# A change to a kernel

A Trainium2 kernel in raw Bass. Each change is traced through the code before it is run; then its result is given, and at the end why.

## The inputs

From the reference program:

~~~python
D_MODEL = 1024
BATCH = 1
SEQ = 512
DEPTH = 2
CTX_LEN = 256
GRID_W = 64
Q_BLOCK = 128
ROPE_THETA = 10000.0
EPS = 1e-6
HEAD_DIM = 64
N_BRANCH = 4
BRANCH_WIDTH = 4 * HEAD_DIM
MLA_HEADS = 4
MLA_Q_LORA = 192
MLA_KV_LORA = 128
MLA_NOPE = 64
MLA_ROPE = 32
MLA_V = 64
MLA_QK = MLA_NOPE + MLA_ROPE
NA_HEADS = 4
NA_ROWS = 8
NA_COLS = 16
DIFF_HEADS = 4
DIFF_DIM = 32
GQA_HEADS = 4
GQA_KV_HEADS = 2
D_FF = 4 * D_MODEL
SPLIT_SIZES = (MLA_Q_LORA, MLA_KV_LORA, MLA_ROPE,
               3 * NA_HEADS * HEAD_DIM,
               3 * DIFF_HEADS * 2 * DIFF_DIM,
               (GQA_HEADS + 2 * GQA_KV_HEADS) * HEAD_DIM,
               N_BRANCH * D_MODEL)
IN_COLS = sum(SPLIT_SIZES)
kernel_name = 'hybrid_gated_branch_dit_block'
_drawn_inputs = setup_inputs
def setup_inputs(seed: int = 0) -> dict:
    key = jax.random.key(seed)
    k = jax.random.split(key, 31)
    L, D = DEPTH, D_MODEL
    def nrm(i, shape, scale):
        return scale * jax.random.normal(k[i], shape, jnp.float32)
    def gain(i, shape):
        return 1.0 + nrm(i, shape, 0.1)
    return {
        'x': nrm(0, (BATCH, SEQ, D), 1.0),
        'c': nrm(1, (BATCH, D), 1.0),
        'ctx': nrm(2, (BATCH, CTX_LEN, D), 1.0),
        'c_ctx': nrm(3, (D,), 1.0),
        'w_ada': nrm(4, (L, D, 6 * D), 0.5 * D ** -0.5),
        'b_ada': nrm(5, (L, 6 * D), 0.02),
        'g_norm1': gain(6, (L, D)),
        'g_norm2': gain(7, (L, D)),
        'w_in': nrm(8, (L, D, IN_COLS), D ** -0.5),
        'g_mla_qa': gain(9, (L, MLA_Q_LORA)),
        'w_mla_uq': nrm(10, (L, MLA_Q_LORA, MLA_HEADS * MLA_QK), MLA_Q_LORA ** -0.5),
        'g_mla_kva': gain(11, (L, MLA_KV_LORA)),
        'w_mla_ukv': nrm(12, (L, MLA_KV_LORA, MLA_HEADS * (MLA_NOPE + MLA_V)), MLA_KV_LORA ** -0.5),
        'g_mla_q': gain(13, (L, MLA_QK)),
        'g_mla_k': gain(14, (L, MLA_QK)),
        'g_na_q': gain(15, (L, HEAD_DIM)),
        'g_na_k': gain(16, (L, HEAD_DIM)),
        'na_rpb': nrm(17, (L, NA_HEADS, 2 * NA_ROWS - 1, 2 * NA_COLS - 1), 0.02),
        'g_diff_q': gain(18, (L, DIFF_DIM)),
        'g_diff_k': gain(19, (L, DIFF_DIM)),
        'diff_lq1': nrm(20, (L, DIFF_DIM), 0.1),
        'diff_lk1': nrm(21, (L, DIFF_DIM), 0.1),
        'diff_lq2': nrm(22, (L, DIFF_DIM), 0.1),
        'diff_lk2': nrm(23, (L, DIFF_DIM), 0.1),
        'g_diff_sub': gain(24, (L, 2 * DIFF_DIM)),
        'g_gqa_q': gain(25, (L, HEAD_DIM)),
        'g_gqa_k': gain(26, (L, HEAD_DIM)),
        'w_branch': nrm(27, (L, N_BRANCH, BRANCH_WIDTH, D), BRANCH_WIDTH ** -0.5),
        'w_out': nrm(28, (L, D, D), D ** -0.5),
        'w_up': nrm(29, (L, D, D_FF), D ** -0.5),
        'w_down': nrm(30, (L, D_FF, D), D_FF ** -0.5),
    }
def setup_inputs(seed=0):
    import zlib
    import numpy as np
    out = dict(_drawn_inputs(seed))
    spreads = {}
    factors = {'g_norm1': 3.587,
     'g_mla_qa': 8.0,
     'g_mla_kva': 8.0,
     'g_mla_q': 8.0,
     'g_mla_k': 8.0,
     'g_na_q': 8.0,
     'g_na_k': 8.0,
     'na_rpb': 8.0,
     'g_diff_q': 8.0,
     'g_diff_k': 8.0,
     'diff_lq1': 8.0,
     'diff_lk1': 8.0,
     'diff_lq2': 8.0,
     'diff_lk2': 8.0,
     'g_diff_sub': 3.187,
     'g_gqa_q': 8.0,
     'g_gqa_k': 8.0}
    for name, (base, spread) in spreads.items():
        noise = np.random.default_rng([zlib.crc32(name.encode()), seed]).standard_normal(out[name].shape)
        drawn = base * np.exp(spread * noise) if base else spread * noise
        out[name] = __import__('jax').numpy.asarray(drawn.astype(out[name].dtype))
    for name, factor in factors.items():
        out[name] = (out[name] * factor).astype(out[name].dtype)
    return out
~~~

## The kernel

This version passes the check below. Parts that the changes do not touch are left out, as marked.

~~~python
import math
from contextlib import ExitStack
import numpy as np
import concourse.bass as bass
from concourse import mybir
D, DEPTH, S, C = 1024, 2, 512, 256
T = S + C
P = 128
KT = D // P
GW, GR = 64, S // 64
HD, NH = 64, 4
QL, KVL, RD, NOPE, QK = 192, 128, 32, 64, 96
# ... lines 13 to 16 left out
NT, NTL = T // P, S // P
# ... lines 18 to 25 stand in the diff
SLOTS = 4
WMAX = 10 * P
ADA0 = 16
ADAN = 48
names = [("qa", 192), ("kva", 128), ("mq", 96), ("mk", 96), ("nq", 64), ("nk", 64), ("dq", 32),
         ("dk", 32), ("sub", 64), ("gq", 64), ("gk", 64), ("lq1", 32), ("lk1", 32), ("lq2", 32), ("lk2", 32)]
GO, _o = {}, 0
for _n, _w in names:
    GO[_n] = (_o, _w)
# ... lines 35 to 41 left out
def program(nc, a, out):
# ... lines 43 to 45 left out
    with ctx:
        sem = lambda name: ctx.enter_context(nc.semaphore(name))
        persistent = lambda name, shape, dt=f32: ctx.enter_context(nc.sbuf_tensor(name, shape, dt))
        x_sb = persistent("x_sb", [P, KT, T])
        w_hi = persistent("w_hi", [P, SLOTS, WMAX], f32r)
# ... lines 51 to 56 stand in the diff
        eps_sb = persistent("eps_sb", [P, 1])
        c_sb = persistent("c_sb", [P, KT, 2])
        csig = persistent("csig", [P, KT, 2])
        csilu = persistent("csilu", [P, KT, 2])
        b_sb = persistent("b_sb", [P, DEPTH, ADAN])
        gn_sb = persistent("gn_sb", [P, DEPTH, 2, KT])
        mod = persistent("mod", [P, DEPTH, ADAN, 2])
        nscale = persistent("nscale", [P, DEPTH, 2, KT, 2])
# ... lines 65 to 70 stand in the diff
        rinv = persistent("rinv", [P, 8, 2])
        KB = 1024
        Z_END = NT * ZC * 4
        F1 = Z_END
        Y0 = F1 + 2 * KT * T * 4
        A0 = (nc.sbuf_usable_end - (Y0 + 25 * KB)) // 64 * 64
        assert nc.sbuf_base <= A0
        at = lambda name, off, shape, dt=f32: nc.alloc_sbuf_tensor_at(name, shape, dt, offset=A0 + off)
        z = at("z", 0, [P, NT, ZC])
# ... lines 80 to 85 stand in the diff
        n_b = at("n_b", Y0 + 6 * KB, [P, 2, T])
        r_sb = at("r_sb", Y0, [P, 2, T])
        q_sb = at("q_sb", Y0 + 6 * KB, [P, 2, T])
        tmp_z = [at("tmp_z0", Y0, [P, NT, 256]), at("tmp_z1", Y0 + 6 * KB, [P, NT, 256])]
        ss_z = at("ss_z", Y0 + 12 * KB, [P, 256])
        ukv_sb = at("ukv_sb", Y0 + 13 * KB, [P, 512])
        uq_sb = at("uq_sb", Y0 + 15 * KB, [P, 2, 384])
# ... lines 93 to 102 stand in the diff
        dtmp = at("dtmp", A_ + 6 * KB, [P, NT, 256])
        QT = at("QT", A_, [P, 2, T])
# ... lines 105 to 113 left out
        ps = ctx.enter_context(nc.psum_tensor("ps", [P, 8, 512], f32))
        flat = ps[:, :, :].rearrange("p b c -> p (b c)")
        ada_ps = ps[:, 7, :]
        const_in = sem("const_in")
        late_in = sem("late_in")
        na_in = sem("na_in")
        w_in = [sem("w_in0"), sem("w_in1")]
# ... lines 121 to 127 stand in the diff
        act_step, dve_step = sem("act_step"), sem("dve_step")
        sq_ready, ssq_done = sem("sq_ready"), sem("ssq_done")
        std_ready, normed, modded, h_ready = sem("std_ready"), sem("normed"), sem("modded"), sem("h_ready")
        z_prod, z_copied = sem("z_prod"), sem("z_copied")
        ss_ready, rt_ready = sem("ss_ready"), sem("rt_ready")
        piece_t, piece_c = sem("piece_t"), sem("piece_c")
# ... lines 134 to 138 left out
        ot_ready, ot_hi, ot_lo = sem("ot_ready"), sem("ot_hi"), sem("ot_lo")
        bank_free = sem("bank_free")
        sig_ready = sem("sig_ready")
        y_hi, y_ready = sem("y_hi"), sem("y_ready")
        a_hi, a_ready = sem("a_hi"), sem("a_ready")
# ... lines 144 to 163 stand in the diff
            b0 = off
            for p in PREP:
# ... lines 166 to 191 left out
            return (na_tiles(t) if b == "na" else list(range(NTL))) + list(range(NTL, NT))
# ... lines 193 to 227 left out
        NSTEP = NP4 + NO + NM
        up_list = lambda l: [("q", t) for t in range(ntq(l))] + [("kv", t) for t in range(NT)]
# ... lines 230 to 235 stand in the diff
        PH = {"pe": pe_phase, "act": act_phase, "dve": dve_phase}
        def barrier(eng, me):
            eng.drain().then_inc(PH[me], 1)
            phase[me] += 1
            for other in PH:
# ... lines 241 to 255 stand in the diff
                sp.dma_start(w_raw[:, k, 0:width], src).then_inc(w_in[k], 16)
            for l in range(DEPTH):
                c0 = CH0(l)
# ... lines 259 to 271 left out
            sp.wait_ge(dve_phase, LAST_PHASE)
            sp.dma_start(out, x_sb[:, :, 0:S]).then_inc(out_done, 16)
# ... lines 274 to 279 stand in the diff
                                        w_hi[:, k, 0:width].bitcast(f32), ALU.subtract).then_inc(w_ready, 1)
            for l in range(DEPTH):
# ... lines 282 to 289 stand in the diff
                for j in range(NO):
                    low(c0 + j, KT * P, j % SLOTS)
# ... lines 292 to 295 left out
        def residual(l, part, m, sg, p):
            for i, (t0, tn) in enumerate(sg):
                ins = nc.vector.scalar_tensor_tensor(
                    x_sb[:, m, t0:t0 + tn], ps[:, 3 * p + 2 * i, 0:tn], mod[:, l, part * KT + m, i:i + 1],
                    x_sb[:, m, t0:t0 + tn], ALU.mult, ALU.add)
            ins.then_inc(bank_free, 1)
        @block.scalar
        def _(act):
            chain = [0]
            def link(ins):
                chain[0] += 1
                ins.then_inc(act_step, 1)
                act.wait_ge(act_step, chain[0])
# ... lines 309 to 313 left out
            def norm(l, which, dst, sg, fresh):
# ... lines 315 to 327 left out
                for kt in range(KT):
# ... lines 329 to 331 left out
                    for v, (t0, tn) in enumerate(sg):
# ... lines 333 to 337 left out
                        link(ins)
# ... lines 339 to 348 stand in the diff
                for dst, src in ((small, a["small"][l:l + 1, :].to_broadcast([P, SM])), (rope_sb, a["rope"]),
# ... lines 350 to 377 stand in the diff
                barrier(act, "act")
                act.wait_ge(ss_ready, l * (NB + 1) + NB + 1)
# ... lines 380 to 386 stand in the diff
                    barrier(act, "act")
# ... lines 388 to 438 left out
                with act.Fori(0, KT) as m:
                    for bb in range(4):
                        act.wait_ge(w_used, m * 4 + (cb + bb + 1))
                        p = bb % 2
                        for i, (t0, tn) in enumerate(sg):
                            ins = nc.scalar.activation(sig[:, p, t0:t0 + tn],
# ... lines 445 to 453 stand in the diff
                    nc.scalar.activation(act0[:, 0, kt, 0:tt], y_sb[:, kt, 0:tt], ACT.Copy).then_inc(y_hi, 1)
                cb += NP4
# ... lines 456 to 460 left out
                def quarter(q, last):
                    for j in range(16):
                        c = q * 16 + (cb + j)
                        act.wait_ge(w_used, c + 1)
                        if j < 8:
# ... lines 466 to 471 left out
                            nc.scalar.activation(act0[:, 0, j, 0:tt], r_sb[:, p, 0:tt], ACT.Square).then_inc(a_hi, 1)
                        if not last:
                            high(c + 4, KT * P, j % SLOTS)
                        elif j < 12:
# ... lines 476 to 484 stand in the diff
                barrier(act, "act")
        @block.vector
        def _(dve):
            chain = [0]
            def link(ins):
                chain[0] += 1
# ... lines 491 to 496 stand in the diff
            def take_scale(l, which):
# ... lines 498 to 501 left out
            def norm(l, which, dst, sg, fresh):
# ... lines 503 to 513 left out
                for kt in range(KT):
# ... lines 515 to 517 left out
                    tt_op(dst[:, 1, kt, 0:tt], n_a[:, kt % 2, 0:tt], dst[:, 0, kt, 0:tt].bitcast(f32),
                          ALU.subtract).then_inc(h_ready, 1)
                norm_no["dve"] += 1
            def sums(src, c0, heads, d, nt, tmp, ss):
                v = src[:, 0:nt, c0:c0 + heads * d]
                w = tmp[:, 0:nt, 0:heads * d]
# ... lines 524 to 560 stand in the diff
                nc.vector.memset(row_mask[64 * i:64 * i + 64, i:i + 1], 1.0)
            for i in range(4):
                nc.vector.memset(row_mask[32 * i:32 * i + 32, 2 + i:3 + i], 1.0)
            ins = nc.vector.memset(eps_sb[:], EPS)
# ... lines 565 to 572 stand in the diff
            barrier(dve, "dve")
            for l in range(DEPTH):
                sg, c0 = segs(l), CH0(l)
                lam_init = 0.8 - 0.6 * math.exp(-0.3 * l)
                norm(l, 0, act1, both, True)
                dve.wait_ge(late_in, 16 * 4 * (l + 1))
                for k in range(NB):
# ... lines 580 to 582 left out
                    for p in group:
# ... lines 584 to 586 left out
                        if p is group[-1]:
                            ins.then_inc(ss_ready, 1)
                        else:
                            link(ins)
                    dve.wait_ge(rt_ready, l * (NB + 1) + k + 1)
                    for p in group:
# ... lines 593 to 601 stand in the diff
                    ins = nc.vector.tensor_reduce(lam_t[:, i:i + 1], lam_p[:, i, :], AX.X, ALU.add)
                ins.then_inc(lam_s, 1)
# ... lines 604 to 613 left out
                for i in range(len(up_list(l))):
# ... lines 615 to 619 left out
                    else:
# ... lines 621 to 624 left out
                        nc.vector.tensor_copy(mlav[:, t, :], ps[:, bank, 256:512]).then_inc(up_copied, 1)
                dve.wait_ge(up_copied, up_base(l) + len(up_list(l)))
# ... lines 627 to 640 stand in the diff
                        dve.wait_ge(piece_t, pb + i + 1)
# ... lines 642 to 711 left out
                    if b == "diff1":
                        dve.wait_ge(o_done, ub + len(us))
# ... lines 714 to 720 stand in the diff
                    tn = ntq(l) * P
                    src = flat[:, (i % 3) * 1024:(i % 3) * 1024 + tn]
                    tt_op(act1[:, 1, i, 0:tn], src, act1[:, 0, i, 0:tn].bitcast(f32), ALU.subtract).then_inc(ot_lo, 1)
# ... lines 724 to 726 left out
                with dve.Fori(0, KT) as m:
                    for bb in range(4):
# ... lines 729 to 734 left out
                        tt = sg[-1][0] + sg[-1][1]
                        if bb:
                            ins.then_inc(gated, 1)
                            dve.wait_ge(gated, m * 3 + (l * 24 + bb))
# ... lines 739 to 746 stand in the diff
                fb += NP4
                for kt in range(KT):
                    dve.wait_ge(y_hi, l * KT + kt + 1)
                    tt_op(act0[:, 1, kt, 0:tt], y_sb[:, kt, 0:tt], act0[:, 0, kt, 0:tt].bitcast(f32),
                          ALU.subtract).then_inc(y_ready, 1)
                for j in range(NO):
                    dve.wait_ge(w_used, c0 + NZ + NP4 + j + 1)
                    residual(l, 2, j, sg, j % 2)
                fb += NO
                barrier(dve, "dve")
# ... lines 757 to 776 stand in the diff
                barrier(dve, "dve")
        @block.tensor
        def _(pe):
            mm, tr = nc.tensor.matmul, nc.tensor.transpose
# ... lines 781 to 790 left out
            def chunk_products(outs, slot, kts, act_t, act_kt, sg, before=None):
                for i, kt in enumerate(kts):
                    if before:
                        before(i)
                    for n, (w, h) in enumerate(((w_hi, 0), (w_hi, 1), (w_lo, 0))):
                        for o, (t0, tn) in zip(outs, sg):
# ... lines 797 to 839 stand in the diff
                    if i >= 2:
# ... lines 841 to 846 left out
                for i, (kind, t) in enumerate(up_list(l)):
# ... lines 848 to 853 left out
                    else:
                        ins = mm(ps[:, bank, :], cT[:, 2, t * P:t * P + P], ukv_sb[:], start=True, stop=True)
                    ins.then_inc(up_done, 1)
# ... lines 857 to 862 stand in the diff
                        for t in range(n):
# ... lines 864 to 915 left out
                for i in range(8):
# ... lines 917 to 921 left out
                        ins = tr(flat[:, c_:c_ + P], z[:, t, c_in:c_in + P], ident[:])
# ... lines 923 to 940 stand in the diff
                    p = j % 2
                    pe.wait_ge(w_ready, cb + j + 1)
                    pe.wait_ge(bank_free, fb + j - 1)
                    def y_rows(kt):
                        pe.wait_ge(y_ready, l * KT + kt + 1)
                    chunk_products([ps[:, 3 * p, :], ps[:, 3 * p + 2, :]], j % SLOTS, range(8), act0, 0, sg,
                                   y_rows if j == 0 else None).then_inc(w_used, 1)
# ... lines 948 to 966 stand in the diff
# ... lines 967 to 982 left out
    o = np.cumsum([0, QL, KVL, RD, 768, 768, 512]).tolist()
# ... lines 984 to 991 stand in the diff
    up = tiles(np.asarray(w_up), P).reshape(L, 4, 8, P, KT * P)
    down = np.asarray(w_down).reshape(L, 4, KT, P, KT, P).transpose(0, 1, 4, 3, 2, 5).reshape(L, 4, 8, P, KT * P)
    arrays["w_ada"] = tiles(np.asarray(w_ada), P).reshape(L * ADAN, P, KT * P)
# ... lines 995 to 1008 left out
    for rot in (HD, RD):
# ... lines 1010 to 1032 left out
    ins = {"in_" + k: v for k, v in arrays.items()}
# ... lines 1034 to 1037 left out
~~~

## The check

Each version is built for the chip and then run in the instruction-level simulator with its race detector on. The run must end, and the outputs must be finite and agree with the reference within bounds. A version can fail by a data race, a semaphore race, a deadlock, NaN or inf, wrong values, a read of memory that it has not written, or a refusal by the build. The simulator fills memory that was never written with NaN and refuses most reads of bytes that still belong to an earlier tile.

## Change 1, to the kernel above

~~~diff
--- before.py
+++ after.py
@@ -18,8 +18,8 @@
 ZG = 480
 NKVG, NQG = 3, 2
 ZC = ZG * (NKVG + NQG)
-CKV, KR, NAK, NAV, DK, DV, GK, GV, CQ, NAQ, DQ, GQ = np.cumsum(
-    [0, 128, 32, 256, 256, 256, 256, 128, 128, 192, 256, 256]).tolist()
+CQ, NAQ, DQ, GQ, CKV, KR, NAK, NAV, DK, DV, GK, GV = np.cumsum(
+    [0, 192, 256, 256, 256, 128, 32, 256, 256, 256, 256, 128]).tolist()
 MLO = NAK
 NZ, NP4, NO, NM = 20, 32, 8, 64
 NCH = NZ + NP4 + NO + NM
@@ -51,6 +51,7 @@
         w_lo = persistent("w_lo", [P, SLOTS, WMAX], f32r)
         w_raw = persistent("w_raw", [P, 2, WMAX])
         ada_w = persistent("ada_w", [P, 2, KT * P])
+        ada_acc = persistent("ada_acc", [P, 2, 2 * P])
         rstd = persistent("rstd", [P, T])
         ident = persistent("ident", [P, P])
         ones = persistent("ones", [P, P])
@@ -65,6 +66,7 @@
         neglam = persistent("neglam", [P, 1])
         lam_t = persistent("lam_t", [P, 4])
         lam_p = persistent("lam_p", [P, 2, DD])
+        ss_m = persistent("ss_m", [P, 48])
         row_mask = persistent("row_mask", [P, 6])
         nmax = persistent("nmax", [P, 8, 2, 2])
         rsum = persistent("rsum", [P, 8, 2, 2])
@@ -80,6 +82,7 @@
         act0 = at("act0", 0, [P, 2, KT, T], f32r)
         act1 = at("act1", F1, [P, 2, KT, T], f32r)
         ada_init = at("ada_init", 0, [P, ADA0, KT * P])
+        ada_acc0 = at("ada_acc0", Y0, [P, 2, KT * P])
         sig = at("sig", 48 * KB, [P, 2, T])
         y_sb = at("y_sb", Y0, [P, KT, T])
         n_a = at("n_a", Y0, [P, 2, T])
@@ -93,10 +96,8 @@
         rope_sb = at("rope_sb", Y0 + 18 * KB, [P, NTL, 192])
         small = at("small", Y0 + 21 * KB, [P, SM])
         A_ = F1
-        mtmp = [at("mtmp0", A_, [P, NT, 384]), None]
+        mtmp = at("mtmp", A_, [P, NT, 384])
         cT = at("cT", A_ + 9 * KB, [P, 3, T])
-        ss_m = at("ss_m", A_ + 18 * KB, [P, 64])
-        mtmp[1] = at("mtmp1", A_ + 19 * KB, [P, NTL, 128])
         mlaq = at("mlaq", A_ + 24 * KB, [P, NT, 384])
         mlak = at("mlak", A_ + 33 * KB, [P, NT, 384])
         mlav = at("mlav", A_ + 42 * KB, [P, NT, 256])
@@ -121,7 +122,10 @@
         w_rounded = sem("w_rounded")
         w_ready = sem("w_ready")
         w_used = sem("w_used")
-        ada_first = sem("ada_first")
+        x_in = sem("x_in")
+        ada_first = [sem(f"ada_first{j}") for j in range(4)]
+        ada_step = sem("ada_step")
+        ada_summed = sem("ada_summed")
         ada_in = [sem("ada_in0"), sem("ada_in1")]
         ada_used = sem("ada_used")
         pe_phase, act_phase, dve_phase = sem("pe_phase"), sem("act_phase"), sem("dve_phase")
@@ -144,20 +148,20 @@
         c_sig, c_ready, lam_e = sem("c_sig"), sem("c_ready"), sem("lam_e")
         ss_ready_d, rt_d = sem("ss_ready_d"), sem("rt_d")
         relu_ready, gated = sem("relu_ready"), sem("gated")
-        mla_prepared, lam_s = sem("mla_prepared"), sem("lam_s")
+        mla_rt, mla_prepared, lam_s, pool_step = sem("mla_rt"), sem("mla_prepared"), sem("lam_s"), sem("pool_step")
         out_done = sem("out_done")
         block = ctx.enter_context(nc.Block())
         segs = lambda l: [(0, S), (S, C)] if l == 0 else [(0, S)]
         both = [(0, S), (S, C)]
         ntq = lambda l: NT if l == 0 else NTL
-        zt = lambda l, g: NT if g < NKVG else ntq(l)
+        zt = lambda l, g: NT if g >= NQG else ntq(l)
         zbase = lambda l, g: sum(zt(k, j) for k in range(l) for j in range(5)) + sum(zt(l, j) for j in range(g))
-        PREP = [("ckv", CKV, 1, 128, "kva", False, 0, 0), ("nak", NAK, 4, 64, "nk", False, 0, 0),
-                ("dk", DK, 8, 32, "dk", False, 32, 1), ("gk", GK, 2, 64, "gk", False, 64, 2),
-                ("cq", CQ, 1, 192, "qa", True, 0, 3), ("naq", NAQ, 4, 64, "nq", True, 0, 3),
-                ("dq", DQ, 8, 32, "dq", True, 32, 3), ("gq", GQ, 4, 64, "gq", True, 64, 3)]
-        NB = 4
-        ready_group = [0, 1, 2, 4]
+        PREP = [("cq", CQ, 1, 192, "qa", True, 0, 0), ("naq", NAQ, 4, 64, "nq", True, 0, 0),
+                ("dq", DQ, 8, 32, "dq", True, 32, 0), ("gq", GQ, 4, 64, "gq", True, 64, 0),
+                ("ckv", CKV, 1, 128, "kva", False, 0, 1), ("nak", NAK, 4, 64, "nk", False, 0, 1),
+                ("dk", DK, 8, 32, "dk", False, 32, 1), ("gk", GK, 2, 64, "gk", False, 64, 2)]
+        NB = 3
+        ready_group = [1, 3, 4]
         ss_off, off = {}, 0
         batch_span = []
         for k in range(NB):
@@ -230,6 +234,7 @@
         up_base = lambda l: sum(len(up_list(k)) for k in range(l))
         h_base = lambda l: l * 3 * KT
         std_seen = lambda l: 2 + 4 * l
+        ADA_STEPS = (2, 4, 6, 10, 12, 14)
         LAST_PHASE = 1 + (4 + 2 * len(BR) + 2) * DEPTH
         phase = {"pe": 0, "act": 0, "dve": 0}
         norm_no, norm_f = {"act": 0, "dve": 0}, {"act": 0, "dve": 0, "pe": 0}
@@ -241,15 +246,33 @@
                 if other != me:
                     eng.wait_ge(PH[other], phase[me])
         CH0 = lambda l: l * NCH
+        def scale_rows(e, link, src, c0, heads, d, nt, ss, g):
+            v = src[:, 0:nt, c0:c0 + heads * d].rearrange("p t (h d) -> p t h d", d=d)
+            link(e.tensor_tensor(v, v, ss.unsqueeze(3).to_broadcast([P, nt, heads, d]), ALU.mult))
+            o, w = GO[g]
+            gb = small[:, o:o + w].unsqueeze(1).unsqueeze(1).to_broadcast([P, nt, heads, d])
+            link(e.tensor_tensor(v, v, gb, ALU.mult))
+        def rope(e, link, src, c0, heads, stride, d, tab, tmp):
+            n, s0 = d // 4, c0 - (stride - d)
+            v = src[:, 0:NTL, s0:s0 + heads * stride].rearrange("p t (h s) -> p t h s", s=stride)[:, :, :, stride - d:stride]
+            w = tmp.rearrange("p t (h d) -> p t h d", d=d)
+            for q in range(4):
+                o = q ^ 1
+                sin = rope_sb[:, :, tab + d + q * n:tab + d + (q + 1) * n].unsqueeze(2).to_broadcast([P, NTL, heads, n])
+                ins = e.tensor_tensor(w[:, :, :, q * n:(q + 1) * n], v[:, :, :, o * n:(o + 1) * n], sin, ALU.mult)
+            link(ins)
+            cos = rope_sb[:, :, tab:tab + d].unsqueeze(2).to_broadcast([P, NTL, heads, d])
+            link(e.tensor_tensor(v, v, cos, ALU.mult))
+            link(e.tensor_tensor(v, v, w, ALU.add))
         @block.sync
         def _(sp):
             for dst, src in ((c_sb, a["cT"]), (b_sb, a["b_ada"]), (gn_sb, a["gn"]), (ident, a["ident"])):
                 sp.dma_start(dst[:], src).then_inc(const_in, 16)
-            for j in range(2):
-                n = ADA0 // 2
+            for j in (0, 2, 1, 3):
+                n = ADA0 // 4
                 sp.dma_start(ada_init[:, j * n:(j + 1) * n, :],
-                             a["w_ada"][j * n:(j + 1) * n].rearrange("j p n -> p j n")).then_inc(ada_first, 16)
-            sp.dma_start(x_sb[:], a["xT"]).then_inc(const_in, 16)
+                             a["w_ada"][j * n:(j + 1) * n].rearrange("j p n -> p j n")).then_inc(ada_first[j], 16)
+            sp.dma_start(x_sb[:], a["xT"]).then_inc(x_in, 16)
             def load(c, src, width, k):
                 if not isinstance(c, int) or c >= 2:
                     sp.wait_ge(w_ready, c - 1)
@@ -274,6 +297,11 @@
             sp.wait_ge(out_done, 16)
         @block.gpsimd
         def _(pool):
+            chain = [0]
+            def link(ins):
+                chain[0] += 1
+                ins.then_inc(pool_step, 1)
+                pool.wait_ge(pool_step, chain[0])
             def low(c, width, k):
                 pool.wait_ge(w_rounded, c + 1)
                 nc.gpsimd.tensor_tensor(w_lo[:, k, 0:width], w_raw[:, k % 2, 0:width],
@@ -282,8 +310,17 @@
                 c0 = CH0(l)
                 for j in range(NZ):
                     low(c0 + j, 2 * ZG, j % SLOTS)
+                for b in range(4):
+                    low(c0 + NZ + b, WMAX, b)
+                pool.wait_ge(mla_rt, l + 1)
+                nq = ntq(l)
+                rot = z[:, 0:NTL, CKV:CKV + P]
+                for src, ss, nt, g in ((mlaq, ss_m[:, 0:4 * nq], nq, "mq"), (mlak, ss_m[:, 24:48], NT, "mk")):
+                    scale_rows(nc.gpsimd, link, src, 0, NH, QK, nt, ss.rearrange("p (t h) -> p t h", h=NH), g)
+                    rope(nc.gpsimd, link, src, NOPE, NH, QK, RD, 128, rot)
+                pool.drain().then_inc(mla_prepared, 1)
                 c0 += NZ
-                with pool.Fori(0, KT) as m:
+                with pool.Fori(1, KT) as m:
                     for b in range(4):
                         low(m * 4 + (c0 + b), WMAX, b)
                 c0 += NP4
@@ -339,10 +376,11 @@
                     tt = sg[-1][0] + sg[-1][1]
                     nc.scalar.activation(dst[:, 0, kt, 0:tt], n_a[:, kt % 2, 0:tt], ACT.Copy).then_inc(modded, 1)
                 norm_no["act"] += 1
-            act.wait_ge(const_in, 16 * 5)
+            act.wait_ge(const_in, 16 * 4)
             nc.scalar.activation(csig[:], c_sb[:], ACT.Sigmoid).then_inc(c_sig, 1)
             for c in range(SLOTS):
                 high(c, 2 * ZG, c, first=True)
+            act.wait_ge(x_in, 16)
             barrier(act, "act")
             for l in range(DEPTH):
                 sg, c0 = segs(l), CH0(l)
@@ -350,28 +388,27 @@
                                  (uq_sb, a["uq"][l]), (ukv_sb, a["ukv"][l])):
                     act.dma_start(dst[:], src).then_inc(late_in, 16)
                 norm(l, 0, act1, both, True)
+                def roots(k):
+                    act.wait_ge(ss_ready, l * (NB + 1) + k + 1)
+                    for p in (p for p in PREP if p[7] == k):
+                        s0 = ss_off[p[0]]
+                        s1 = s0 + (ntq(l) if p[5] else NT) * p[2]
+                        ins = nc.scalar.activation(ss_z[:, s0:s1], ss_z[:, s0:s1], ACT.Sqrt)
+                    ins.then_inc(rt_ready, 1)
                 for g in range(5):
                     n = zt(l, g)
                     for tt in range(n):
-                        if tt == n - 1:
+                        if tt == 3 and g in (2, 4):
+                            roots(g // 2 - 1)
+                        if tt == n - 2:
                             for i in range(4):
                                 cc = 4 * g + 4 + i
                                 high(c0 + cc, 2 * ZG if cc < NZ else WMAX, cc % SLOTS)
-                        act.wait_ge(z_prod, zbase(l, g) + tt + 1)
-                        nc.scalar.activation(z[:, tt, g * ZG:(g + 1) * ZG], ps[:, (zbase(l, g) + tt) % 2, 0:ZG],
+                        k = zbase(l, g) + tt
+                        act.wait_ge(z_prod, k + 1)
+                        nc.scalar.activation(z[:, tt, g * ZG:(g + 1) * ZG], ps[:, k % 4, 0:ZG],
                                              ACT.Copy).then_inc(z_copied, 1)
-                    if g in (1, 2, 3):
-                        k = g - 1
-                        act.wait_ge(ss_ready, l * (NB + 1) + k + 1)
-                        s0, s1 = batch_span[k]
-                        nc.scalar.activation(ss_z[:, s0:s1], ss_z[:, s0:s1], ACT.Sqrt).then_inc(rt_ready, 1)
-                k = 3
-                act.wait_ge(ss_ready, l * (NB + 1) + k + 1)
-                for i, p in enumerate([p for p in PREP if p[7] == 3]):
-                    s0 = ss_off[p[0]]
-                    s1 = s0 + ntq(l) * p[2]
-                    ins = nc.scalar.activation(ss_z[:, s0:s1], ss_z[:, s0:s1], ACT.Sqrt)
-                ins.then_inc(rt_ready, 1)
+                roots(2)
                 act.wait_ge(lam_s, l + 1)
                 nc.scalar.activation(lam_t[:, 2:4], lam_t[:, 0:2], ACT.Exp).then_inc(lam_e, 1)
                 barrier(act, "act")
@@ -380,7 +417,7 @@
                 for s0, s1 in ((0, 4 * ntq(l)), (24, 48)):
                     ins = nc.scalar.activation(ss_m[:, s0:s1], ss_m[:, s0:s1], ACT.Sqrt)
                 ins.then_inc(rt_ready, 1)
-                act.wait_ge(mla_prepared, l + 1)
+                act.wait_ge(mla_rt, l + 1)
                 act.dma_start(na_T[:], a["na_rows"][l].rearrange("h p n -> p h n")).then_inc(na_in, 16)
                 act.dma_start(na_mask[:], a["na_mask"]).then_inc(na_in, 16)
                 for b in BR:
@@ -445,9 +482,10 @@
                                                        ps[:, 3 * p, 0:tn] if i == 0 else ps[:, 3 * p + 2, 0:tn], ACT.Sigmoid)
                         ins.then_inc(sig_ready, 1)
                         high(m * 4 + (cb + bb + 4), WMAX, bb)
-                        if ada_on:
-                            act.wait_ge(ada_used, m * 4 + (bb + 1))
-                            act.dma_start(ada_w[:, bb % 2, :], a["w_ada"][m * 4 + (ADA0 + bb + 2)]).then_inc(ada_in[bb % 2], 16)
+                        if ada_on and bb % 2 == 1:
+                            act.wait_ge(ada_summed, m * 2 + (2 + bb // 2 + 1))
+                            for i in range(2):
+                                act.dma_start(ada_w[:, i, :], a["w_ada"][m * 4 + (ADA0 + bb + 1 + i)]).then_inc(ada_in[i], 16)
                 barrier(act, "act")
                 tt = sg[-1][0] + sg[-1][1]
                 for kt in range(KT):
@@ -476,9 +514,11 @@
                             high(c + 4, KT * P, j % SLOTS)
                         elif l + 1 < DEPTH:
                             high(c + 4, 2 * ZG, j % SLOTS)
-                        if ada_on and j < 12 and not (last and j >= 10):
-                            act.wait_ge(ada_used, q * 12 + (NP4 + j + 1))
-                            act.dma_start(ada_w[:, j % 2, :], a["w_ada"][q * 12 + (ADAN + j + 2)]).then_inc(ada_in[j % 2], 16)
+                        if ada_on and j in ADA_STEPS and not (last and j == ADA_STEPS[-1]):
+                            n = ADA_STEPS.index(j)
+                            act.wait_ge(ada_summed, q * 6 + (2 + NP4 // 2 + n + 1))
+                            for i in range(2):
+                                act.dma_start(ada_w[:, i, :], a["w_ada"][q * 12 + (ADAN + 2 * n + 2 + i)]).then_inc(ada_in[i], 16)
                 with act.Fori(0, 3) as q:
                     quarter(q, False)
                 quarter(3, True)
@@ -491,6 +531,17 @@
                 ins.then_inc(dve_step, 1)
                 dve.wait_ge(dve_step, chain[0])
             tt_op = nc.vector.tensor_tensor
+            def row_products(w, acc, n, count):
+                for kt in range(KT):
+                    for v in range(2):
+                        o = acc[:, v, :].rearrange("p (n c) -> p n c", c=P)
+                        wk = w[:, 0:n, kt * P:(kt + 1) * P]
+                        if kt == 0:
+                            ins = nc.vector.tensor_scalar(o, wk, csilu[:, kt, v:v + 1], None, ALU.mult)
+                        else:
+                            dve.wait_ge(ada_step, count + (2 * kt + v - 1))
+                            ins = nc.vector.scalar_tensor_tensor(o, wk, csilu[:, kt, v:v + 1], o, ALU.mult, ALU.add)
+                        ins.then_inc(ada_summed if (kt, v) == (KT - 1, 1) else ada_step, 1)
             def take_mod(l, j0, j1):
                 src = ada_ps[:, l * 2 * ADAN + 2 * j0:l * 2 * ADAN + 2 * j1].rearrange("p (j v) -> p j v", v=2)
                 link(tt_op(mod[:, l, j0:j1, :], src, b_sb[:, l, j0:j1].unsqueeze(2).to_broadcast([P, j1 - j0, 2]), ALU.add))
@@ -524,37 +575,10 @@
                 link(tt_op(w, v, v, ALU.mult))
                 link(nc.vector.tensor_reduce(ss, w.rearrange("p t (h d) -> p t h d", d=d), AX.X, ALU.add))
                 return nc.vector.tensor_scalar(ss, ss, 1.0 / d, EPS, ALU.mult, ALU.add)
-            def scale_rows(src, c0, heads, d, nt, ss, g, mul):
+            def inverse(ss, mul):
                 link(nc.vector.reciprocal(ss, ss))
-                for t in range(nt):
-                    v = src[:, t, c0:c0 + heads * d].rearrange("p (h d) -> p h d", d=d)
-                    ins = tt_op(v, v, ss[:, t, :].unsqueeze(2).to_broadcast([P, heads, d]), ALU.mult)
-                link(ins)
-                o, w = GO[g]
-                for t in range(nt):
-                    v = src[:, t, c0:c0 + heads * d].rearrange("p (h d) -> p h d", d=d)
-                    gb = small[:, o:o + w].unsqueeze(1).to_broadcast([P, heads, d])
-                    if mul == 1.0:
-                        ins = tt_op(v, v, gb, ALU.mult)
-                    else:
-                        ins = nc.vector.scalar_tensor_tensor(v, v, mul, gb, ALU.mult, ALU.mult)
-                link(ins)
-            def rope(src, c0, heads, stride, d, tab, tmp):
-                n = d // 4
-                for t in range(NTL):
-                    s0 = c0 - (stride - d)
-                    v = src[:, t, s0:s0 + heads * stride].rearrange("p (h s) -> p h s", s=stride)[:, :, stride - d:stride]
-                    w = tmp[:, t, 0:heads * d].rearrange("p (h d) -> p h d", d=d)
-                    cos = rope_sb[:, t, tab:tab + d].unsqueeze(1).to_broadcast([P, heads, d])
-                    sin = rope_sb[:, t, tab + d:tab + 2 * d]
-                    for q in range(4):
-                        o = q ^ 1
-                        ins = tt_op(w[:, :, q * n:(q + 1) * n], v[:, :, o * n:(o + 1) * n],
-                                    sin[:, q * n:(q + 1) * n].unsqueeze(1).to_broadcast([P, heads, n]), ALU.mult)
-                    link(ins)
-                    link(tt_op(v, v, cos, ALU.mult))
-                    ins = tt_op(v, v, w, ALU.add)
-                link(ins)
+                if mul != 1.0:
+                    link(nc.vector.tensor_scalar(ss, ss, mul, None, ALU.mult))
             nc.vector.memset(ones[:], 1.0)
             link(nc.vector.memset(row_mask[:], 0.0))
             for i in range(2):
@@ -565,8 +589,12 @@
             link(ins)
             dve.drain().then_inc(bank_free, 2)
             dve.wait_ge(c_sig, 1)
-            dve.wait_ge(const_in, 16 * 5)
+            dve.wait_ge(const_in, 16 * 4)
             tt_op(csilu[:], c_sb[:], csig[:], ALU.mult).then_inc(c_ready, 1)
+            dve.wait_ge(c_ready, 1)
+            for j in range(2):
+                dve.wait_ge(ada_first[2 + j], 16)
+                row_products(ada_init[:, 8 + 4 * j:12 + 4 * j, :], ada_acc0[:, :, j * 512:(j + 1) * 512], 4, 15 * j)
             dve.wait_ge(pe_phase, 1)
             take_mod(0, 0, ADA0)
             take_scale(0, 0)
@@ -593,9 +621,11 @@
                         nt = ntq(l) if p[5] else NT
                         ss = ss_z[:, ss_off[p[0]]:ss_off[p[0]] + nt * p[2]].rearrange("p (t h) -> p t h", h=p[2])
                         mul = {"naq": HD ** -0.5, "dq": DD ** -0.5, "gq": HD ** -0.5}.get(p[0], 1.0)
-                        scale_rows(z, p[1], p[2], p[3], nt, ss, p[4], mul)
+                        inverse(ss, mul)
+                        scale_rows(nc.vector, link, z, p[1], p[2], p[3], nt, ss, p[4])
                         if p[6]:
-                            rope(z, p[1], p[2], p[3], p[3], 0 if p[6] == 64 else 128, tmp_z[1])
+                            rope(nc.vector, link, z, p[1], p[2], p[3], p[3], 0 if p[6] == 64 else 128,
+                                 tmp_z[1][:, 0:NTL, 0:p[2] * p[3]])
                 for i, (u, v) in enumerate((("lq1", "lk1"), ("lq2", "lk2"))):
                     u, v = GO[u][0], GO[v][0]
                     link(tt_op(lam_p[:, i, :], small[:, u:u + DD], small[:, v:v + DD], ALU.mult))
@@ -627,14 +657,12 @@
                 barrier(dve, "dve")
                 ssq = ss_m[:, 0:4 * ntq(l)].rearrange("p (t h) -> p t h", h=4)
                 ssk = ss_m[:, 24:48].rearrange("p (t h) -> p t h", h=4)
-                link(sums(mlaq, 0, 4, QK, ntq(l), mtmp[0], ssq))
-                sums(mlak, 0, 4, QK, NT, mtmp[0], ssk).then_inc(ss_ready, 1)
+                link(sums(mlaq, 0, 4, QK, ntq(l), mtmp, ssq))
+                sums(mlak, 0, 4, QK, NT, mtmp, ssk).then_inc(ss_ready, 1)
                 dve.wait_ge(rt_ready, l * (NB + 1) + NB + 1)
-                scale_rows(mlaq, 0, 4, QK, ntq(l), ssq, "mq", QK ** -0.5)
-                scale_rows(mlak, 0, 4, QK, NT, ssk, "mk", 1.0)
-                rope(mlaq, NOPE, 4, QK, RD, 128, mtmp[1])
-                rope(mlak, NOPE, 4, QK, RD, 128, mtmp[1])
-                dve.drain().then_inc(mla_prepared, 1)
+                inverse(ssq, QK ** -0.5)
+                link(nc.vector.reciprocal(ssk, ssk))
+                dve.drain().then_inc(mla_rt, 1)
                 for b in BR:
                     pb = piece_base(l, b)
                     for i, (src, col, w, n, dsts) in enumerate(pieces(l, b)):
@@ -714,7 +742,8 @@
                         ss = ss_z[:, 0:4 * ntq(l)].rearrange("p (t h) -> p t h", h=4)
                         sums(z, DQ, 4, 64, ntq(l), dtmp, ss).then_inc(ss_ready_d, 1)
                         dve.wait_ge(rt_d, l + 1)
-                        scale_rows(z, DQ, 4, 64, ntq(l), ss, "sub", 1.0 - lam_init)
+                        inverse(ss, 1.0 - lam_init)
+                        scale_rows(nc.vector, link, z, DQ, 4, 64, ntq(l), ss, "sub")
                     barrier(dve, "dve")
                 for i in range(8):
                     dve.wait_ge(ot_hi, l * 8 + i + 1)
@@ -739,8 +768,13 @@
                             ins = tt_op(y_sb[:, m, 0:tt], y_sb[:, m, 0:tt], sig[:, p, 0:tt], ALU.add)
                         ins.then_inc(bank_free, 1)
                         dve.wait_ge(bank_free, m * 4 + (fb + bb + 1))
+                        if l == 0 and bb % 2 == 0:
+                            for i in range(2):
+                                dve.wait_ge(ada_in[i], m * 32 + 16 * (bb // 2 + 1))
+                            dve.wait_ge(ada_used, m * 2 + bb // 2)
+                            row_products(ada_w, ada_acc, 2, m * 30 + (30 + 15 * (bb // 2)))
                 if l == 0:
-                    dve.wait_ge(ada_used, NP4)
+                    dve.wait_ge(ada_used, NP4 // 2)
                     take_mod(0, ADA0, ADAN)
                     take_scale(0, 1)
                 barrier(dve, "dve")
@@ -757,20 +791,27 @@
                 norm(l, 1, act1, sg, True)
                 cb = c0 + NZ + NP4 + NO
                 def quarter(q):
-                    for j in range(8):
-                        dve.wait_ge(a_hi, q * 8 + (l * 32 + j + 1))
-                        tt_op(q_sb[:, j % 2, 0:tt], r_sb[:, j % 2, 0:tt], r_sb[:, j % 2, 0:tt], ALU.mult).then_inc(bank_free, 1)
-                        dve.wait_ge(bank_free, q * 16 + (fb + j + 1))
-                        tt_op(act0[:, 1, j, 0:tt], q_sb[:, j % 2, 0:tt], act0[:, 0, j, 0:tt].bitcast(f32),
-                              ALU.subtract).then_inc(a_ready, 1)
-                    for j in range(8):
-                        dve.wait_ge(w_used, q * 16 + (cb + 8 + j + 1))
-                        residual(l, 5, j, sg, j % 2)
-                        dve.wait_ge(bank_free, q * 16 + (fb + 8 + j + 1))
+                    for j in range(16):
+                        if j < 8:
+                            dve.wait_ge(a_hi, q * 8 + (l * 32 + j + 1))
+                            tt_op(q_sb[:, j % 2, 0:tt], r_sb[:, j % 2, 0:tt], r_sb[:, j % 2, 0:tt], ALU.mult).then_inc(bank_free, 1)
+                            dve.wait_ge(bank_free, q * 16 + (fb + j + 1))
+                            tt_op(act0[:, 1, j, 0:tt], q_sb[:, j % 2, 0:tt], act0[:, 0, j, 0:tt].bitcast(f32),
+                                  ALU.subtract).then_inc(a_ready, 1)
+                        else:
+                            dve.wait_ge(w_used, q * 16 + (cb + j + 1))
+                            residual(l, 5, j - 8, sg, j % 2)
+                            dve.wait_ge(bank_free, q * 16 + (fb + j + 1))
+                        if l == 0 and j + 1 in ADA_STEPS:
+                            n = ADA_STEPS.index(j + 1)
+                            for i in range(2):
+                                dve.wait_ge(ada_in[i], q * 96 + 16 * (NP4 // 2 + n + 1))
+                            dve.wait_ge(ada_used, q * 6 + (NP4 // 2 + n))
+                            row_products(ada_w, ada_acc, 2, q * 90 + (30 + 15 * (NP4 // 2) + 15 * n))
                 with dve.Fori(0, 4) as q:
                     quarter(q)
                 if l == 0:
-                    dve.wait_ge(ada_used, NP4 + ADAN)
+                    dve.wait_ge(ada_used, (NP4 + ADAN) // 2)
                     take_mod(1, 0, ADAN)
                     take_scale(1, 0)
                     take_scale(1, 1)
@@ -797,43 +838,51 @@
                             ins = mm(o[:, 0:tn], w[:, slot, kt * P:kt * P + P], act_t[:, h, act_kt + i, t0:t0 + tn],
                                      start=i == 0 and n == 0, stop=i == len(kts) - 1 and n == 2)
                 return ins
-            def ada_product(w, col):
+            def column_sums(acc, n, col):
+                for i in range(n):
+                    for v in range(2):
+                        ins = mm(col(2 * i + v), acc[:, v, i * P:(i + 1) * P], ones[:, 0:1], start=True, stop=True)
+                return ins
+            pe.wait_ge(const_in, 16 * 4)
+            pe.wait_ge(c_ready, 1)
+            for j in range(KT):
+                if j % 4 == 0:
+                    pe.wait_ge(ada_first[j // 4], 16)
                 for kt in range(KT):
-                    ins = mm(ada_ps[:, col] if not isinstance(col, int) else ada_ps[:, col:col + 2],
-                             w[:, kt * P:kt * P + P], csilu[:, kt, :], start=kt == 0, stop=kt == KT - 1)
-                return ins
-            pe.wait_ge(const_in, 16 * 5)
-            pe.wait_ge(c_ready, 1)
-            for j in range(ADA0):
-                if j % (ADA0 // 2) == 0:
-                    pe.wait_ge(ada_first, 32)
-                ada_product(ada_init[:, j, :], 2 * j)
+                    mm(ada_ps[:, 2 * j:2 * j + 2], ada_init[:, j, kt * P:kt * P + P], csilu[:, kt, :],
+                       start=kt == 0, stop=kt == KT - 1)
+            pe.wait_ge(ada_summed, 2)
+            column_sums(ada_acc0, KT, lambda i: ada_ps[:, 2 * KT + i:2 * KT + i + 1])
             barrier(pe, "pe")
             for l in range(DEPTH):
                 sg, c0 = segs(l), CH0(l)
                 norm(both, True)
                 for g in range(5):
                     n = zt(l, g)
-                    for tt in range(n):
-                        k = zbase(l, g) + tt
-                        if g == 0 and tt == 0:
-                            pe.wait_ge(std_ready, std_seen(l))
-                        elif k >= 2:
-                            pe.wait_ge(z_copied, k - 1)
+                    for tt in range(0, n, 2):
+                        for k in (zbase(l, g) + tt, zbase(l, g) + tt + 1):
+                            if g == 0 and tt == 0:
+                                pe.wait_ge(std_ready, std_seen(l))
+                            if k >= 4:
+                                pe.wait_ge(z_copied, k - 3)
                         for kt in range(KT):
                             if tt == 0 and kt % 2 == 0:
                                 pe.wait_ge(w_ready, c0 + 4 * g + kt // 2 + 1)
                             if g == 0 and tt == 0:
                                 pe.wait_ge(h_ready, h_base(l) + kt + 1)
                             slot, w0 = (4 * g + kt // 2) % SLOTS, (kt % 2) * ZG
-                            for i, (h, w) in enumerate(((0, w_hi), (1, w_hi), (0, w_lo))):
-                                ins = mm(ps[:, k % 2, 0:ZG], act1[:, h, kt, tt * P:tt * P + P], w[:, slot, w0:w0 + ZG],
-                                         start=kt == 0 and i == 0, stop=kt == KT - 1 and i == 2)
-                            if tt == n - 1 and kt % 2 == 1 and kt < KT - 1:
-                                ins.then_inc(w_used, 1)
-                        ins.then_inc(z_prod, 1)
-                        if tt == n - 1:
-                            pe.drain().then_inc(w_used, 1)
+                            for ti in (tt, tt + 1):
+                                k = zbase(l, g) + ti
+                                for i, (h, w) in enumerate(((0, w_hi), (1, w_hi), (0, w_lo))):
+                                    ins = mm(ps[:, k % 4, 0:ZG], act1[:, h, kt, ti * P:ti * P + P], w[:, slot, w0:w0 + ZG],
+                                             start=kt == 0 and i == 0, stop=kt == KT - 1 and i == 2)
+                                if kt == KT - 1:
+                                    ins.then_inc(z_prod, 1)
+                            if tt == n - 2 and kt % 2 == 1:
+                                if kt < KT - 1:
+                                    ins.then_inc(w_used, 1)
+                                else:
+                                    pe.drain().then_inc(w_used, 1)
                 barrier(pe, "pe")
                 pb = piece_base(l, "up")
                 for i, (col, w, n) in enumerate(((CQ, P, ntq(l)), (CQ + P, 64, ntq(l)), (CKV, P, NT))):
@@ -857,6 +906,8 @@
                 barrier(pe, "pe")
                 for b in BR:
                     pb = piece_base(l, b)
+                    if b == "mla":
+                        pe.wait_ge(mla_prepared, l + 1)
                     for i, (src, col, w, n, dst) in enumerate(pieces(l, b)):
                         if i >= 2:
                             pe.wait_ge(piece_c, pb + i - 1)
@@ -923,18 +974,21 @@
                     ins.then_inc(ot_ready, 1)
                 barrier(pe, "pe")
                 cb, fb = c0 + NZ, 2 + l * NSTEP
-                pe.wait_ge(h_ready, h_base(l) + 2 * KT)
+                def h_rows(base):
+                    return lambda kt: pe.wait_ge(h_ready, h_base(l) + base * KT + kt + 1)
                 with pe.Fori(0, KT) as m:
                     for bb in range(4):
                         p = bb % 2
-                        if l == 0:
-                            pe.wait_ge(ada_in[p], m * 32 + 16 * (bb // 2 + 1))
-                            ada_product(ada_w[:, p, :], bass.ds(m * 8 + (2 * ADA0 + 2 * bb), 2)).then_inc(ada_used, 1)
                         pe.wait_ge(w_ready, m * 4 + (cb + bb + 1))
                         pe.wait_ge(bank_free, m * 4 + (fb + bb - 1))
-                        chunk_products([ps[:, 3 * p, :], ps[:, 3 * p + 2, 0:C]], bb, range(8), act0, 0, sg)
+                        chunk_products([ps[:, 3 * p, :], ps[:, 3 * p + 2, 0:C]], bb, range(8), act0, 0, sg,
+                                       h_rows(1) if bb == 0 else None)
                         chunk_products([ps[:, 3 * p + 1, :], ps[:, 3 * p + 2, C:2 * C]], bb, range(8, 10), act1, 2 * bb,
                                        sg).then_inc(w_used, 1)
+                        if l == 0 and bb % 2 == 1:
+                            pe.wait_ge(ada_summed, m * 2 + (2 + bb // 2 + 1))
+                            column_sums(ada_acc, 2, lambda i: ada_ps[:, bass.ds(m * 8 + (2 * ADA0 + 2 * (bb - 1) + i), 1)]
+                                        ).then_inc(ada_used, 1)
                 barrier(pe, "pe")
                 cb, fb = cb + NP4, fb + NP4
                 for j in range(NO):
@@ -948,19 +1002,20 @@
                 barrier(pe, "pe")
                 norm(sg, True)
                 cb, fb = cb + NO, fb + NO
-                pe.wait_ge(h_ready, h_base(l) + 3 * KT)
                 with pe.Fori(0, 4) as q:
                     for j in range(16):
                         p = j % 2
-                        if l == 0 and j < 12:
-                            pe.wait_ge(ada_in[p], q * 96 + 16 * (16 + j // 2 + 1))
-                            ada_product(ada_w[:, p, :], bass.ds(q * 24 + (2 * ADAN + 2 * j), 2)).then_inc(ada_used, 1)
                         pe.wait_ge(w_ready, q * 16 + (cb + j + 1))
                         pe.wait_ge(bank_free, q * 16 + (fb + j - 1))
                         def a_rows(kt):
                             pe.wait_ge(a_ready, q * 8 + (l * 32 + kt + 1))
                         chunk_products([ps[:, 3 * p, :], ps[:, 3 * p + 2, :]], j % SLOTS, range(8),
-                                       act1 if j < 8 else act0, 0, sg, a_rows if j == 8 else None).then_inc(w_used, 1)
+                                       act1 if j < 8 else act0, 0, sg, a_rows if j == 8 else h_rows(2) if j == 0 else None).then_inc(w_used, 1)
+                        if l == 0 and j in ADA_STEPS:
+                            n = ADA_STEPS.index(j)
+                            pe.wait_ge(ada_summed, q * 6 + (2 + NP4 // 2 + n + 1))
+                            column_sums(ada_acc, 2, lambda i: ada_ps[:, bass.ds(q * 24 + (2 * ADAN + 4 * n + i), 1)]
+                                        ).then_inc(ada_used, 1)
                 barrier(pe, "pe")
 def kernel(x, c, ctx, c_ctx, w_ada, b_ada, g_norm1, g_norm2, w_in, g_mla_qa, w_mla_uq, g_mla_kva, w_mla_ukv,
            g_mla_q, g_mla_k, g_na_q, g_na_k, na_rpb, g_diff_q, g_diff_k, diff_lq1, diff_lk1, diff_lq2, diff_lk2,
@@ -984,8 +1039,8 @@
     na, df, gq = o[3], o[4], o[5]
     col = lambda b, n: np.arange(b, b + n)
     gq_cols = np.concatenate([col(gq + HD * h, HD) for h in GQA_ORDER])
-    order = np.concatenate([col(o[1], KVL), col(o[2], RD), col(na + 256, 512), col(df + 256, 512), col(gq + 256, 256),
-                            col(o[0], QL), col(na, 256), col(df, 256), gq_cols])
+    order = np.concatenate([col(o[0], QL), col(na, 256), col(df, 256), gq_cols,
+                            col(o[1], KVL), col(o[2], RD), col(na + 256, 512), col(df + 256, 512), col(gq + 256, 256)])
     wz = w_in[:, :, order].reshape(L, KT // 2, 2, P, 5, ZG).transpose(0, 4, 1, 3, 2, 5).reshape(L, NZ, P, 2 * ZG)
     gates = tiles(w_in[:, :, o[6]:], P).reshape(L, 4, KT, P, KT * P).transpose(0, 2, 1, 3, 4)
     wb = np.asarray(w_branch).reshape(L, 4, 2, P, KT, P).transpose(0, 4, 1, 3, 2, 5).reshape(L, KT, 4, P, 2 * P)
~~~

### Trace

1. The hunks in order.
- z columns: CQ 0, NAQ 192, DQ 448, GQ 704, CKV 960, KR 1088, NAK 1120, NAV 1376, DK 1632, DV 1888, GK 2144, GV 2272.
- New SBUF: `ada_acc` (2 KiB), persistent `ss_m`, and `ada_acc0` at Y0. `mtmp[1]` is gone.
- Semaphores: `x_in`, `ada_first[4]`, `ada_step`, `ada_summed`, `mla_rt`, `pool_step`.
- `zt`, `PREP`, `NB` 4 to 3, `ready_group`.
- `scale_rows` and `rope` take an engine and whole-tile views. Sync loads are reordered. Pool gains the MLA scaling and rope.
- ACT: roots, banks `k % 4`, paired ada loads. DVE: `row_products`, `inverse`. PE: `column_sums`, paired z tiles, `h_rows`. Host column order.

2. Space. In bytes per partition: x_sb 24576, w_hi 20480, w_lo 20480, w_raw 10240, ada_w 8192, ada_acc 2048, rstd 3072, ident and ones 1024, together 90112. The small tensors add about 2.7 KB. The lower block is Y0 + 25 KB = 57600 + 49152 + 25600 = 132352. The sum of these is about 225.2 KB decimal against 229376 active. The old sum was about 222.9 KB and passed, which already exceeds 208 KiB (212992), so `sbuf_usable_end` lies above that here. Its value is not printed; against 229376 these leave about 4 KB, less what the lines left out allocate. This stays a small risk.

3. Column order. Widths 192+256+256+256 = 960 = 2*480, so all q columns are groups 0 and 1, matching `NQG` and `zt`. DK ends at 1888, below 1920, so batch 1 is ready after group 3; GK is in group 4. `ready_group = [1, 3, 4]` agrees. The host `order` lists the same sequence. `MLO = NAK` moves with it; its uses are left out.

4. First ada rows. Sync fills rows 4j..4j+3 under `ada_first[j]`. PE waits 0 and 1 for rows 0..7; DVE waits 2 and 3 for rows 8..15. In `row_products`, instruction number n = 2kt+v waits `count + n - 1`, so 0..n-2 are done, including the earlier write of the same accumulator half. Each call adds 15 to `ada_step` and one to `ada_summed`; the counts 0 and 15 agree. Does the last `ada_summed` cover the kt=7, v=0 write, which increments `ada_step`? The Trainium skill's TensorE page states that VectorE is strict FIFO, and the printed `residual` relies on its second instruction's increment in the same way. `column_sums` contracts over partitions with `ones`, and column 16+2i+v is row 8+i. `ones` was written before the DVE drain that precedes these products.

5. Overlaps at the start. `ada_acc0` spans Y0..Y0+8 KB, over n_a and n_b. `ada_init` spans 64 KB, into act1. All norm writes follow the first barrier, which PE joins after its last read. ACT waits `x_in` 16 before that barrier, which covers x_sb for the others.

6. z products. n is 6 or 4, always even. A pair waits `z_copied >= k - 3`, so tile k-4 has left bank k%4. Layer 1 begins at k=30 and waits 27; the old bank user, tile 26, is copied. Does ACT block PE by calling `high` at tt = n-2? For the pair (n-2, n-1) PE needs tiles up to n-5 copied; ACT has copied n-2 tiles. All four `w_used` increments arrive, the last by a drain. No cycle.

7. Roots. ACT waits batch 0 at g=2, tt=3 and batch 1 at g=4, tt=3. Groups 1 and 3 are fully copied by then, and DVE needs nothing later. Each layer gives 3+1 = `NB + 1` increments to `ss_ready` and `rt_ready`. In layer 1 the root spans use `ntq(l)`, so no unwritten statistics are read.

8. Weight stream on Pool. After 20 z chunks, Pool makes P4 chunks 20..23 before `mla_rt`, then the loop starts at 1, so chunk numbers continue at 24. ACT rounds 20..23 during g=4. No wait on `w_ready` for chunk 24 comes before the attention phase ends, so Pool may stop at `mla_rt`.

9. MLA work on Pool. DVE drains into `mla_rt` after the inverses; Pool reads ss_m, small and rope_sb. `rot` is z columns 960..1087, ending exactly at KR, four heads of 32. Does anything still read CKV? The cT transposes lie before the barrier that precedes `mla_rt`. `rot` is written before it is read. The four rotated products touch disjoint quarters, each core works on its own partitions in order, and `link` waits on completion before the next dependent step. Partitions never cross, so the GPSIMD warning about different cores does not apply. No PSUM operand appears. PE waits `mla_prepared` before the mla pieces.

10. ACT now starts the `na_T` and `na_mask` DMAs after `mla_rt`, while Pool still reads mlaq, mlak, rope_sb and small. mtmp is dead by then, and ss_m and the scratch moved out of that region. The addresses of na_T and na_mask are in lines left out, so an overlap with rope_sb cannot be settled. small stays live for "sub", and mlaq and mlak for mla.

11. View shapes. `scale_rows` uses a partition dim plus three free dims (t, h, d). `sums` already hands the same rank to `tensor_reduce`. The Trainium skill's SBUF page speaks of a 4-D operand layout. For the rope of mlaq, `s0` = 64-64 = 0 and the slice 64..95 of each 96 is right. Moving the scale factor into `ss` gives the same product.

12. Gated phase. ada_w rows: initial 16, 17, with the initial loads in omitted lines; at bb=1 rows 4m+18, 19; at bb=3 rows 4m+20, 21. DVE waits `ada_in` 32m+16 or 32m+32. For m=0, DVE bb=0 sums to 3, PE bb=1 waits 3 and writes columns 32..35 (rows 16, 17). DVE bb=2 waits `ada_used` 1. For m=7, bb=3 PE waits 18; `ada_used` ends at 16 = `NP4 // 2`. DVE starts bb=0 products without needing PE bb=1, so there is no cycle.

13. MLP phase. n=0: `ada_in` 16*17 holds rows 48, 49; `ada_step` base is 30+240 = 270. DVE computes after j=1, PE sums after j=2 into column 96, and ACT reloads at j=2 with rows 50, 51. Six calls per quarter match 90, 96 and 6. In the last quarter j=12 loads rows 94, 95 and j=14 is skipped. The final `ada_used` is 40.

14. `h_rows`. Could ACT write r_sb, or DVE y_sb, while norm still reads n_a? The first chunk waits `h_ready` for kt=7 before its `w_used`, so the first consumer follows the whole norm. The statistics banks were read before rstd, and so before the first h row.

15. Weighing. No fault follows from the printed lines. The riskiest new access is Pool's in-place rope on mlaq and mlak with z scratch, beside ACT's earlier NA loads; it is closed towards PE by `pe.wait_ge(mla_prepared, l + 1)` and towards its inputs by `mla_rt`. Open are the placement of the NA buffers and the exact usable end of SBUF. The forecast is a pass.

Verdict before the run: it passes the check (chance of passing: 77 in 100).

### Result

The version passed the check.

## Why change 1 passed

A near version deadlocked:

~~~text
DeadlockException: Deadlock detected!
simulate(): machine quiescent with 29 timeline(s) still parked — deadlock:
  core 0 I-1210: parked on SemWait { wait: SyncWait { sync_type: semaphore, id: 103, ant_name: Some("w_in0"), wait_mode: sem_ge_imm, wait_value: Some(192), wait_reg: None }, receive_overhead_ns: 4 }
  core 0 I-14926: parked on SemWait { wait: SyncWait { sync_type: semaphore, id: 106, ant_name: Some("w_ready"), wait_mode: sem_ge_reg, wait_value: None, wait_reg: Some("SP_tmp_159") }, receive_overhead_ns: 0 }
[cut]
~~~

From that version to this one:

~~~diff
--- before.py
+++ after.py
@@ -311,4 +311,6 @@
                 for j in range(NZ):
                     low(c0 + j, 2 * ZG, j % SLOTS)
+                for b in range(4):
+                    low(c0 + NZ + b, WMAX, b)
                 pool.wait_ge(mla_rt, l + 1)
                 nq = ntq(l)
@@ -319,5 +321,5 @@
                 pool.drain().then_inc(mla_prepared, 1)
                 c0 += NZ
-                with pool.Fori(0, KT) as m:
+                with pool.Fori(1, KT) as m:
                     for b in range(4):
                         low(m * 4 + (c0 + b), WMAX, b)
~~~

The easiest place to break is the new `pool.wait_ge(mla_rt, l + 1)` in the middle of the weight stream. In the last z group (g = 4), at `if tt == n - 2:`, ACT calls `high` for chunks 20 to 23. This is before the barrier that DVE needs on its way to `mla_rt`. `w_raw` holds two chunks, and `load` waits `sp.wait_ge(w_ready, c - 1)`, so chunk 22 cannot be loaded until `low` has processed chunk 20.

In the near version Pool stops at `mla_rt` after chunk 19. The message shows a wait on `w_in0` for 192. At 16 per load, that is the twelfth even chunk, number 22. The waiter is likely ACT inside `high`. The other parked wait, on `w_ready` through `SP_tmp_159`, is likely SP's, for value 21. The cycle is: ACT needs load 22, SP needs `low` of chunk 20, Pool needs `mla_rt`, and DVE needs ACT at the barrier.

`for b in range(4): low(c0 + NZ + b, WMAX, b)` ahead of the wait breaks the cycle, and `pool.Fori(1, KT)` keeps each chunk processed once.

The rule comes from the code: a stage of a two-deep ring may not block on an event that needs a chunk more than two past the last one it has processed. The message confirms it.

On a chip. No chip run of this version is shown, and a pass in the simulator leaves that open.

The trace in hindsight. The forecast was right. Step 8 decided it: it places chunks 20 to 23 before `mla_rt` and sees that ACT rounds them during g = 4. It never names the two `w_raw` slots or SP's wait, so it does not show why early calls are required. The first two, for chunks 20 and 21, are the ones that let SP load chunks 22 and 23.

Step 8 is also false in "No wait on w_ready for chunk 24 comes before the attention phase ends". SP's `load` of chunk 26 waits `w_ready` 25 and can park there early. That is harmless, since ACT rounds chunk 24 only in the gated phase.

Steps 2 and 10 rested on an unprinted space limit and NA addresses. The pass settles that the build fits and that the simulator finds no race there.

To carry over. When a stage of a buffered stream gains a wait or other work mid-stream, list the chunks other engines must round or load before that wait can be met, using the ring depth, and check that the stage processes enough of them first.
